# A change to a kernel

A Trainium2 kernel in Tile. Each change is traced through the code before it is run; then its result is given, and at the end why.

## The inputs

From the reference program:

~~~python
D_MODEL = 1024
BATCH = 1
SEQ = 512
DEPTH = 1
D_MIX = D_MODEL
W_CONF = D_MIX // 4
W_POOL = D_MIX // 4
W_SCONV = D_MIX // 4
W_ATTN = D_MIX - W_CONF - W_POOL - W_SCONV
CONF_WIDTH = 31
POOL_WINDOWS = (2, 4, 8, 16)
POOL_GROUP = W_POOL // len(POOL_WINDOWS)
SCONV_WIDTH = 3
ATTN_HEAD_DIM = 64
ATTN_HEADS = W_ATTN // ATTN_HEAD_DIM
ATTN_BLOCK = 128
SPLIT_SIZES = (W_CONF, W_CONF, W_POOL, W_SCONV, W_SCONV, W_SCONV, W_ATTN, W_ATTN, W_ATTN)
D_IN = sum(SPLIT_SIZES)
PEER_HEADS = 8
PEER_NKEYS = 128
PEER_EXPERTS = PEER_NKEYS * PEER_NKEYS
PEER_DKEY = 256
PEER_TOPK = 16
PEER_CHUNK = 128
DEEPNORM_ALPHA = (2 * DEPTH) ** 0.25
DEEPNORM_BETA = (8 * DEPTH) ** -0.25
LN_EPS = 1e-5
kernel_name = "hybrid_headgroup_peer_deepnorm"
_first_inputs = setup_inputs
_narrow_inputs = setup_inputs
~~~

The reference program's inputs, by name, type and shape:

~~~text
x: float32 [1, 512, 1024]
w_in: float32 [1, 1024, 2304]
conv_a_w: float32 [1, 31, 256]
conv_a_b: float32 [1, 256]
norm_a_g: float32 [1, 256]
norm_a_b: float32 [1, 256]
pool_w: float32 [1, 4, 64, 64]
pool_scale: float32 [1, 256]
conv_c_w: float32 [1, 3, 256]
w_out: float32 [1, 1024, 1024]
ln1_g: float32 [1, 1024]
ln1_b: float32 [1, 1024]
peer_wq: float32 [1, 1024, 2048]
peer_keys: float32 [1, 8, 2, 128, 128]
peer_u: float32 [1, 16384, 1024]
peer_v: float32 [1, 16384, 1024]
ln2_g: float32 [1, 1024]
ln2_b: float32 [1, 1024]
~~~

## The kernel

This version passes the check below. Parts that the changes do not touch are left out, as marked.

~~~python
from collections import deque
from contextlib import ExitStack
import numpy as np
import concourse.bass as bass
import concourse.tile as tile
from concourse import mybir
from concourse._compat import with_exitstack
F32 = mybir.dt.float32
FR = mybir.dt.float32r
F16 = mybir.dt.float16
BF = mybir.dt.bfloat16
I32 = mybir.dt.int32
U32 = mybir.dt.uint32
AF = mybir.ActivationFunctionType
OP = mybir.AluOpType
AX = mybir.AxisListType
PSUM = bass.MemoryType.PSUM
ALPHA = 2.0 ** 0.25
EPS = 1e-5
NEG = -1e30
T = 512
D = 1024
NI = 128
NB = T // 128
NH = 8
TOPK = 16
WINDOWS = (2, 4, 8, 16)
ROWLEN = [TOPK // (a + 1) for a in range(TOPK)]
START = np.concatenate([[0], np.cumsum(ROWLEN)[:-1]]).astype(np.float32)
NCAND = int(sum(ROWLEN))
ROWGROUPS = []
for _a in range(TOPK):
    if ROWGROUPS and ROWGROUPS[-1][2] == ROWLEN[_a]:
        ROWGROUPS[-1][1] += 1
    else:
        ROWGROUPS.append([_a, 1, ROWLEN[_a]])
SPT = 256
NU = SPT // 128
ND = T - SPT
GSCALE = 4096.0
SG = 32
TG = 512 // SG
NG = ND // TG
NQ = NI // SG
RB = 64
RAMP = 16
RFILL = 3
TFILL = (20, 12, 4, 2, 4)
NWARM = 11
GA = 3
NGAT = 8
EH = 16
SPW = (5, 3, 5)
SPB = (14, 30, 32)
GWIN = ((15, 31), (32, 62), (64, 94))
def constants():
    p = np.arange(128)
    ident = np.eye(128, dtype=np.float32)
    ntri = -(p[:, None] >= p[None, :]).astype(np.float32)
    mneg = (p[:, None] >= p[None, :]).astype(np.float32) * np.float32(NEG)
    nones = -np.ones((128, 128), np.float32)
    mean = np.full((128, 128), 1.0 / 256, np.float32)
    icnt = np.zeros((128, 2, 16), np.float32)
    for c in range(2):
        for h in range(2):
            icnt[64 * h:64 * h + 64, c, :] = 1.0 / np.minimum(np.arange(16) + 1, WINDOWS[2 * c + h])
    def rows(a):
        return np.broadcast_to(np.asarray(a, np.float32).reshape(1, -1), (128, np.size(a)))
    start = rows(np.repeat(START, TOPK))
    rank = rows(np.repeat(np.arange(TOPK), TOPK))
    dstart = rows(np.diff(START, prepend=0))
    iota = rows(np.repeat(np.arange(128), 4))
    parts = dict(ident=ident, ntri=ntri, mneg=mneg, nones=nones, mean=mean, icnt=icnt.reshape(128, 32),
                 dstart=dstart, start=start, rank=rank, iota=iota)
    where, o = {}, 0
    for k, a in parts.items():
        where[k] = (o, a.shape[1])
        o += a.shape[1]
    return np.ascontiguousarray(np.concatenate(list(parts.values()), axis=1)), where
CST, WHERE = constants()
NCS = WHERE["start"][0]
@with_exitstack
def hybrid_kernel(ctx, tc, cst, xT, x, w_in, conv_a, vec_a, pool_w, conv_c, w_out, ln,
                  wq, keysT, uT, u, v, out):
    nc = tc.nc
    act, dve, pe, pool, sp = nc.scalar, nc.vector, nc.tensor, nc.gpsimd, nc.sync
    ctx.enter_context(tc.manual_schedule())
    const = ctx.enter_context(tc.tile_pool(name="const", bufs=1))
    wts = ctx.enter_context(tc.tile_pool(name="wts", bufs=1))
    xtp = ctx.enter_context(tc.tile_pool(name="xtp", bufs=1))
    psw = ctx.enter_context(tc.tile_pool(name="psw", bufs=2, space=PSUM))
    dram = ctx.enter_context(tc.tile_pool(name="dram", bufs=1, space=bass.MemoryType.DRAM))
    def copy_act(o, i, scale=1.0):
        return act.activation(o, i, AF.Copy, scale=scale)
    def sub(o, a, b, eng=dve):
        eng.tensor_tensor(out=o, in0=a, in1=b, op=OP.subtract)
    def split(raw, hi, lo, eng=dve):
        copy_act(hi, raw)
        sub(lo, raw, hi.bitcast(F32), eng)
    def load_raw(src):
        raw = wts.tile([128, 8, 128], F32, name="wraw", bufs=3)
        sp.dma_start(raw, src)
        return raw
    def split_w(raw, eng=dve, where=wts, bufs=2):
        hi = where.tile([128, 8, 128], FR, name="whi", bufs=bufs)
        lo = where.tile([128, 8, 128], FR, name="wlo", bufs=bufs)
        split(raw, hi, lo, eng)
        return hi, lo
    def three_pass(ps, lhs, rhs, start, stop):
        (lh, ll), (rh, rl) = lhs, rhs
        pe.matmul(ps, lh, rh, start=start, stop=False)
        pe.matmul(ps, lh, rl, start=False, stop=False)
        pe.matmul(ps, ll, rh, start=False, stop=stop)
    def mm8(ps, w, xs, cols, ks=range(8)):
        for k in ks:
            three_pass(ps, (w[0][:, k, :], w[1][:, k, :]), (xs[0][:, k, cols], xs[1][:, k, cols]), k == 0, k == 7)
    ident = const.tile([128, 128], F32, name="ident")
    iota = const.tile([128, 128, 4], F16, name="iota")
    eps = const.tile([128, 1], F32, name="eps")
    one = const.tile([128, 1], F32, name="one")
    startc = const.tile([128, TOPK, TOPK], F16, name="startc")
    rankc = const.tile([128, TOPK, TOPK], F16, name="rankc")
    dstart = const.tile([128, TOPK], F32, name="dstart")
    i1T = const.tile([128, ND], F16, name="i1T")
    i2T = const.tile([128, ND], F16, name="i2T")
    gTh = const.tile([128, ND], F16, name="gTh")
    gTl = const.tile([128, ND], F16, name="gTl")
    x1Td = tuple(xtp.tile([128, 8, ND], FR, name=n) for n in ("x1Tdh", "x1Tdl"))
    x1s = [xtp.tile([128, D], F32, name=f"x1s{i}") for i in range(NU)]
    x1d = dram.tile([128, NB, D], F32, name="x1d")
    qctx = ctx.enter_context(ExitStack())
    qsp = qctx.enter_context(tc.tile_pool(name="qsp", bufs=2, side="right"))
    x1Ts = tuple(qsp.tile([128, 8, SPT], FR, name=n, bufs=1) for n in ("x1Tsh", "x1Tsl"))
    x1T = (x1Ts, x1Td)
    with ExitStack() as fctx:
        mx = fctx.enter_context(tc.tile_pool(name="mx", bufs=1))
        mixps = fctx.enter_context(ExitStack())
        fps = mixps.enter_context(tc.tile_pool(name="mps", bufs=1, space=PSUM))
        xh = mx.tile([128, 8, T], FR, name="bigh")
        xl = mx.tile([128, 8, T], FR, name="bigl")
        order = [2, 0, 12, 14, 16, 17, 3, 1, 13, 15, 4, 5, 10, 6, 11, 7, 8, 9]
        raws, splits = {}, {}
        def fetch(i):
            if i < len(order):
                raws[i] = load_raw(w_in[order[i]])
        def ready(i, eng=pool):
            if i in raws:
                splits[i] = split_w(raws.pop(i), eng)
        def ready_halves(i, eng):
            raw = raws.pop(i)
            splits[i] = [wts.tile([128, 8, 128], FR, name=n, bufs=2) for n in ("whi", "wlo")]
            for k in (slice(0, 4), slice(4, 8)):
                split(raw[:, k], *(t[:, k] for t in splits[i]), eng)
        xr = mx.tile([128, 8, T], F32, name="wo")
        def load_x(k):
            sp.dma_start(xr[:, k, :], xT[:, k, :])
        def split_x(k):
            split(xr[:, k, :], xh[:, k, :], xl[:, k, :])
        zero = mx.tile([128, T], BF, name="sp", bufs=1)
        dve.memset(zero, 0.0)
        wps = psw.tile([128, T], F32, name="w")
# ... lines 162 to 174 left out
        cva = mx.tile([128, 2, 31], F32, name="cva")
        sp.dma_start(cva, conv_a)
        va = mx.tile([128, 4, 2], F32, name="va")
        sp.dma_start(va, vec_a)
        cs = mx.tile([128, NCS], F32, name="cs")
        sp.dma_start(cs, cst[:, :NCS])
        cs2 = mx.tile([128, CST.shape[1] - NCS], F32, name="ab", bufs=1)
        sp.dma_start(cs2, cst[:, NCS:])
        cvc = mx.tile([128, 2, 3], F32, name="cvc")
        sp.dma_start(cvc, conv_c)
        pw = mx.tile([128, 2, 128], F32, name="pw")
        pool.memset(pw, 0.0)
        for g in range(4):
            h = 64 * (g % 2)
            sp.dma_start(pw[h:h + 64, g // 2, h:h + 64], pool_w[g])
        def cut(name):
            o, n = WHERE[name]
            return cs[:, o:o + n] if o < NCS else cs2[:, o - NCS:o - NCS + n]
        dve.memset(eps, EPS)
        dve.memset(one, 1.0)
        dve.tensor_copy(ident, cut("ident"))
        identb = mx.tile([128, 128], BF, name="identb")
        dve.tensor_copy(identb, cut("ident"))
        mneg = mx.tile([128, 128], BF, name="mneg")
# ... lines 199 to 202 left out
        dve.tensor_copy(dstart, cut("dstart"))
        ntri, nones, meanm = cut("ntri"), cut("nones"), cut("mean")
        tri = [mx.tile([128, 128], FR, name=n) for n in ("trir", "onesr")]
        for t, a in zip(tri, (ntri, nones)):
            dve.tensor_copy(t, a)
        icnt = cut("icnt").rearrange("p (c t) -> p c t", c=2)
        fills = deque()
        def soon(n, h):
            fills.insert(n, lambda: attn_p(h))
        def fill(n):
            for _ in range(n):
                if fills:
                    fills.popleft()()
        step = [0]
        begun = {}
        def begin(i):
            last = i == len(order) - 1
            ps = psw.tile([128, T], F32, name="w") if last else fps.tile([128, T], F32, name="b", bufs=3)
            mm8(ps, splits.pop(i), (xh, xl), slice(0, T))
            begun[i] = ps
        def project(n, consume):
            i = step[0]
            step[0] += 1
            if i not in begun:
                begin(i)
            ps = begun.pop(i)
            fetch(i + 3)
            fill(n)
            r = consume(ps)
            ready(i + 2)
            return r
        qT = mx.tile([128, 2, T], F32, name="qT")
        kvh = mx.tile([128, 4 * 2 * T + 64], F32, name="kvh")
# ... lines 236 to 238 left out
        def put(n, dst, c, scale=1.0):
            project(n, lambda ps: copy_act(dst[:, c, :], ps, scale=scale))
        def put_v(n, c):
            vT = mx.tile([128, T], F32, name="sg", bufs=2)
            project(n, lambda ps: copy_act(vT, ps))
            return vT
        def turn_v(c, vT):
            ps = psw.tile([128, NB, 128], F32, name="w")
            for b in range(NB):
                pe.transpose(ps[:, b, :], vT[:, 128 * b:128 * b + 128], ident)
            copy_act(vt[:, :, 128 * c:128 * c + 128], ps)
        OFF = [0, 512, 1024, 896]
        NK = [512, 384, 256, 128]
        att = {}
        def attn_z(h):
            c, hp = divmod(h, 2)
            rows = slice(64 * hp, 64 * hp + 64)
            z = fps.tile([128, 3 * 512], F32, name="z", bufs=1)
# ... lines 257 to 262 left out
            ab = mx.tile([128, 1280], F32, name="ab", bufs=1)
# ... lines 264 to 267 left out
        def attn_p(h):
            z, ab = att[h]
            s = mx.tile([128, 1280], F32, name="sp", bufs=1)
            dve.scalar_tensor_tensor(s, z[:, :1280], 0.0, ab, op0=OP.max, op1=OP.add)
            hi = mx.tile([128, 1280 - 128], FR, name="sh", bufs=1)
            lo = mx.tile([128, 1280 - 128], FR, name="ab", bufs=1)
            parts = [(s[:, :OFF[3]], slice(0, OFF[3])), (s[:, OFF[2]:1280], slice(OFF[3], 1280 - 128))]
            for raw, c in parts:
                copy_act(hi[:, c], raw)
            for raw, c in parts:
                sub(lo[:, c], raw, hi[:, c].bitcast(F32))
            att[h] = (z, s, hi, lo)
        def attn_s(h):
# ... lines 281 to 291 left out
            w = mx.tile([128, 1280], F32, name="ab", bufs=1)
            act.activation(w, z[:, :1280], AF.Exp)
            att[h] = w
        def attn_o(h):
# ... lines 296 to 298 left out
            if hp == 0:
                att["av"] = psw.tile([128, T], F32, name="w")
# ... lines 301 to 308 left out
        ua = mx.tile([128, 2, 30 + T], F32, name="ua")
        dve.memset(ua[:, :, :30], 0.0)
        hA = mx.tile([128, 2, T], F32, name="hA")
        def gate(n, c):
            sg = mx.tile([128, T], F32, name="sg", bufs=2)
            project(n, lambda ps: act.activation(sg, ps, AF.Sigmoid))
            return sg
        def times(dst, b):
            return lambda ps: dve.tensor_tensor(out=dst, in0=ps, in1=b, op=OP.mult)
        def value(n, c, sg):
            project(n, times(ua[:, c, 30:], sg))
            def tap(j):
                a = (hA, hB)[j % 2][:, c, :]
                src, w = ua[:, c, j:j + T], cva[:, c, j:j + 1]
                if j == 0:
                    dve.tensor_scalar(a, src, w, va[:, 0, c:c + 1], op0=OP.mult, op1=OP.add)
                elif j == 1:
                    dve.tensor_scalar(a, src, w, None, op0=OP.mult)
                else:
                    dve.scalar_tensor_tensor(a, src, w, a, op0=OP.mult, op1=OP.add)
# ... lines 329 to 331 left out
        ut = mx.tile([128, 2, 2 + T], F32, name="ut")
# ... lines 333 to 335 left out
        def short_value(n, c, g):
            project(n, times(ut[:, c, 2:], g))
            h = mx.tile([128, T], F32, name="h3", bufs=2)
            fills.append(lambda: dve.tensor_scalar(h, ut[:, c, 0:T], cvc[:, c, 0:1], None, op0=OP.mult))
            for j in range(1, 3):
                fills.append(lambda j=j: dve.scalar_tensor_tensor(h, ut[:, c, j:j + T], cvc[:, c, j:j + 1], h,
                                                                  op0=OP.mult, op1=OP.add))
            h3[c] = h
        def short_out(n, c):
            project(n, times(ut[:, c, 2:], h3[c]))
        L = 16 + T
        up, dn = slice(64, 128), slice(0, 64)
        pooled = mx.tile([128, 2, T], F32, name="pooled")
        def pool_in(n, c):
            p = mx.tile([128, L], F32, name="pp", bufs=2)
            pool.memset(p[:, :16], 0.0)
            project(n, lambda ps: copy_act(p[:, 16:], ps))
            sums = [kvh[:, 6 * T + L * i:6 * T + L * i + L] for i in range(2)]
            def dbl(dst, src, d, r):
                fills.append(lambda: dve.tensor_copy(dst[r, :d], src[r, :d]))
                fills.append(lambda: dve.tensor_tensor(out=dst[r, d:], in0=src[r, d:], in1=src[r, :L - d], op=OP.add))
            def finish(r, s, w):
                t16 = mx.tile([128, 16], F32, name="t16", bufs=2)
                fills.append(lambda: dve.scalar_tensor_tensor(pooled[r, c, 16:], s[r, 32:], 1.0 / w, p[r, 32:],
                                                              op0=OP.mult, op1=OP.subtract))
                fills.append(lambda: dve.tensor_tensor(out=t16[r], in0=s[r, 16:32], in1=icnt[r, c, :], op=OP.mult))
                fills.append(lambda: sub(pooled[r, c, :16], t16[r], p[r, 16:32]))
# ... lines 363 to 373 left out
        def pool_mix(c):
            pm = fps.tile([128, T], F32, name="b", bufs=3)
            pe.matmul(pm, pw[:, c, :], pooled[:, c, :], start=True, stop=True)
            act.activation(pooled[:, c, :], pm, AF.Copy, scale=va[:, 3, c:c + 1])
        wo = [mx.tile([128, 8, 512], F32, name=n) for n in ("wo", "wo1")]
# ... lines 379 to 418 left out
        pm = fps.tile([128, T], F32, name="b", bufs=3)
        for c in range(2):
            pe.matmul(pm, meanm, hA[:, c, :], start=c == 0, stop=c == 1)
        sq = [mx.tile([128, T], F32, name="sg", bufs=2) for c in range(2)]
# ... lines 423 to 425 left out
        ysp, wsp = {}, {}
        def y_split(k, y, hi, lo, eng=dve):
            copy_act(hi, y)
            sub(lo, y, hi.bitcast(F32), eng)
            ysp[k] = (hi, lo)
        def wo_split(k, eng=dve):
            raw = wo[0][:, k:k + 2, :]
            tiles = [wts.tile([128, 8, 128], FR, name=n, bufs=2).rearrange("p a c -> p (a c)").rearrange(
                "p (k c) -> p k c", k=2) for n in ("whi", "wlo")]
            split(raw, *tiles, eng)
            for i in range(2):
                wsp[k + i] = [t[:, i, :] for t in tiles]
        short_out(0, 0)
        attn_o(3)
        ylo = mx.tile([128, 2, T], FR, name="sh", bufs=1)
        for c in range(2):
            y_split(6 + c, qT[:, c, :], mx.tile([128, T], FR, name="pp", bufs=2), ylo[:, c, :], pool)
# ... lines 443 to 445 left out
        pv = fps.tile([128, T], F32, name="b", bufs=3)
        for c in range(2):
            pe.matmul(pv, meanm, sq[c], start=c == 0, stop=c == 1)
        rs = mx.tile([128, T], F32, name="h3", bufs=2)
        act.activation(rs, pv, AF.Sqrt, bias=eps)
        dve.reciprocal(rs, rs)
        short_out(0, 1)
        yh = mx.tile([128, 8, T], FR, name="bigh")
        ylo = mx.tile([128, 2, T], FR, name="ua")
# ... lines 455 to 461 left out
        fps = qctx.enter_context(tc.tile_pool(name="fps", bufs=1, space=PSUM))
        xb = mx.tile([128, 4, D], F32, name="bigl")
        lnr = [mx.tile([128, D], F32, name=n, bufs=1) for n in ("ab", "sp")]
# ... lines 465 to 472 left out
        first = [fps.tile([128, 512], F32, name="b", bufs=6) for _ in range(NB)]
        def mix_first(k):
            for b in range(NB):
                s = slice(128 * b, 128 * b + 128)
                three_pass(first[b], [y[:, s] for y in ysp[k]], wsp[k], k == korder[0], k == korder[-1])
        st = [mx.tile([128, 2, 6], F32, name="st", bufs=4) for _ in range(NB)]
        def add_half(b, hf, ps):
            cc = slice(512 * hf, 512 * hf + 512)
            r = xb[:, b, cc]
            dve.scalar_tensor_tensor(r, r, ALPHA, ps, op0=OP.mult, op1=OP.add)
            dve.bn_stats(st[b][:, hf, :], r)
# ... lines 484 to 490 left out
        for c in range(2):
            y_split(c, hA[:, c, :], yh[:, 4 + c, :], mx.tile([128, T], FR, name="sg", bufs=2))
# ... lines 493 to 495 left out
        wh = mx.tile([128, 8, 512], FR, name="kvh")
        wl = mx.tile([128, 8, 512], FR, name="wo")
# ... lines 498 to 504 left out
        def mix_second(b):
            s = slice(128 * b, 128 * b + 128)
            ps = fps.tile([128, 512], F32, name="b", bufs=6)
            for i, k in enumerate(korder):
                three_pass(ps, [y[:, s] for y in ysp[k]], (wh[:, k, :], wl[:, k, :]), i == 0, i == 7)
            add_half(b, 1, ps)
            mvs[b] = mx.tile([128, 2], F32, name="mv", bufs=2)
            dve.bn_aggr(mvs[b], st[b].rearrange("p a b -> p (a b)"))
        def mix_norm(b):
            r, mv = xb[:, b, :], mvs.pop(b)
            sd = mx.tile([128, 1], F32, name="sd", bufs=2)
            act.activation(sd, mv[:, 1:2], AF.Sqrt, bias=eps)
            dve.scalar_tensor_tensor(r, r, mv[:, 0:1], lnr[0], op0=OP.subtract, op1=OP.mult)
            dve.reciprocal(sd, sd)
            x1 = x1s[b] if b < NU else r
            dve.scalar_tensor_tensor(x1, r, sd, lnr[1], op0=OP.mult, op1=OP.add)
            x1t[b] = x1
        def turn_x(b):
            x1 = x1t.pop(b)
            for q in range(2):
                ps = fps.tile([128, 4, 128], F32, name="b", bufs=6)
# ... lines 526 to 535 left out
        def q_half(h, hf):
            if hf == 0:
                hq[h] = fps.tile([128, T], F32, name="b", bufs=6)
            cc = slice(256 * hf, 256 * hf + 256)
            mm8(hq[h][:, cc], hw[h], x1T[hf], slice(0, 256))
# ... lines 541 to 549 left out
    mp = ctx.enter_context(tc.tile_pool(name="mp", bufs=1))
    ring = mp.tile([128, RB, ND], F32, name="ring")
    idxs = [mp.tile([128, 128], I32, name=f"idx{i}") for i in range(NU)]
    gss = [mp.tile([128, 128], F32, name=f"gs{i}") for i in range(NU)]
    idxT = mp.tile([128, SPT], I32, name="idxT")
    usplit, uraw, gl = {}, {}, {}
    ucount = [0, 0]
    def u_load(b):
        while ucount[0] <= min(b, NI - 1):
            uraw[ucount[0]] = load_raw(uT[ucount[0]])
            ucount[0] += 1
    def u_split(b, eng=dve, *where):
        while ucount[1] <= min(b, NI - 1):
            usplit[ucount[1]] = split_w(uraw.pop(ucount[1]), eng, *where)
            ucount[1] += 1
    def h_part(b, ps, ks):
        mm8(ps, usplit[b], x1Td, slice(0, ND), ks)
        if ks[-1] == 7:
            usplit.pop(b)
            if b < RAMP:
                gl[b] = ring[:, SG + b, :]
            else:
                gl[b] = mp.tile([128, ND], F32, name="gl", bufs=2)
            act.activation(gl[b], ps, AF.Gelu_apprx_tanh)
    def h_psum():
        return psw.tile([128, 512], F32, name="w")[:, :ND]
    def h_block(b):
        h_part(b, h_psum(), range(8))
    ramp = [0, None, 0]
    extra = set()
    def ramp_split(*where):
        if ucount[1] < RAMP:
            u_load(ucount[1])
            u_split(ucount[1], pool, *where)
            u_load(ucount[1])
    def ramp_owed(n):
        while n and ramp[2]:
            ramp_split()
            ramp[2] -= 1
            n -= 1
    def ramp_fill(n, keep=False):
        for _ in range(n):
            b, k = divmod(ramp[0], 8)
            if b == ucount[1]:
                return
            if k == 0:
                ramp[1] = h_psum()
            h_part(b, ramp[1], [k])
            ramp[0] += 1
            if k == 7 and b not in extra:
                ramp[2] += 1
                if not keep:
                    ramp_owed(9)
    with ExitStack() as rctx:
        rt = rctx.enter_context(tc.tile_pool(name="rt", bufs=1, side="right"))
        keys = {}
        def keys_load(hp):
            if hp < 16:
                keys[hp] = rt.tile([128, 128], F32, name="keys", bufs=3)
                sp.dma_start(keys[hp], keysT[:, hp, :])
        for hp in range(3):
            keys_load(hp)
        bsA = rt.tile([128, NB, NH, TOPK], F32, name="bsA")
        i1A = rt.tile([128, NB, NH, TOPK], F32, name="i1A")
        i2A = rt.tile([128, NB, NH, TOPK], F32, name="i2A")
        pkz = [rt.tile([128, NB, TOPK + 1], F32, name=f"pkz{i}") for i in range(2)]
        i2z = [rt.tile([128, NB, TOPK + 1], F32, name=f"i2z{i}") for i in range(2)]
# ... lines 617 to 619 left out
        def scores(hp, q):
            ps = fps.tile([128, NB, 128], F32, name="b", bufs=6)
            for b in range(NB):
                pe.matmul(ps[:, b, :], q[:, 128 * b:128 * b + 128], keys[hp], start=True, stop=True)
            keys_load(hp + 3)
            sc = rt.tile([128, NB, 128], F32, name="sc", bufs=3)
            copy_act(sc, ps)
            return sc
        def top16(val, idx, src):
            for r8 in range(2):
                s8 = slice(8 * r8, 8 * r8 + 8)
                for b in range(NB):
                    dve.max(val[:, b, s8], src[:, b, :])
                for b in range(NB):
                    dve.max_index(idx[:, b, s8], val[:, b, s8], src[:, b, :])
                if r8 == 0:
                    for b in range(NB):
                        dve.match_replace(src[:, b, :], val[:, b, s8], src[:, b, :], -3e38)
        def route_a(hp, sc):
            h, half = divmod(hp, 2)
            if half == 0:
                tops[h] = (rt.tile([128, 2, NB, TOPK], F32, name="s_top", bufs=2),
                           rt.tile([128, 2, NB, TOPK], U32, name="i_top", bufs=2))
            s_top, i_top = tops[h]
            top16(s_top[:, half], i_top[:, half], sc)
            if half == 0:
                pool.tensor_scalar(pkz[h % 2][:, :, 1:], i_top[:, 0], 64.0, None, op0=OP.mult)
            else:
                pool.tensor_copy(i2z[h % 2][:, :, 1:], i_top[:, 1])
        def route_b(h):
            s_top, i_top = tops.pop(h)
            dl = rt.tile([128, 2, NB, TOPK], F32, name="dl", bufs=2)
            cand = rt.tile([128, NB, NCAND], F32, name="cand", bufs=2)
# ... lines 653 to 662 left out
        def lookup(val, table, delta, dt=F32):
            ge = rt.tile([128, NB, TOPK, TOPK], F16, name="ge", bufs=2)
            dve.tensor_tensor(out=ge, in0=val[:, :, None, :].to_broadcast([128, NB, TOPK, TOPK]),
                              in1=table[:, None].to_broadcast([128, NB, TOPK, TOPK]), op=OP.is_ge)
            pr = rt.tile([128, NB, TOPK, TOPK], dt, name="pr", bufs=2)
            pool.tensor_tensor(out=pr, in0=ge, in1=delta[:, :, :, None].to_broadcast([128, NB, TOPK, TOPK]), op=OP.mult)
            return pr
        def add_up(dst, pr):
            with nc.allow_low_precision(reason="whole numbers below 2**14"):
                dve.tensor_reduce(out=dst, in_=pr.rearrange("p t a s -> p t s a"), axis=AX.X, op=OP.add)
        def add_half(dst, pr):
            n = TOPK // 2
            while n:
                o = pr[:, :, :n] if n > 1 else dst[:, :, None]
                dve.tensor_tensor(out=o, in0=pr[:, :, :n], in1=pr[:, :, n:2 * n], op=OP.add)
                n //= 2
        def route_c(h, dl, cand):
            pos = rt.tile([128, NB, TOPK], U32, name="pos", bufs=2)
            top16(bsA[:, :, h, :], pos, cand)
            pf = rt.tile([128, NB, TOPK], F16, name="pf", bufs=2)
            dve.tensor_copy(pf, pos)
            return dl, pf, lookup(pf, startc, dl[:, 0])
        def route_d(h, dl, pf, pr):
            pki = rt.tile([128, NB, TOPK], I32, name="pki", bufs=2)
            add_up(pki, pr)
            sti = rt.tile([128, NB, TOPK], I32, name="sti", bufs=2)
            dve.tensor_scalar(sti, pki, 63, None, op0=OP.bitwise_and)
            i1i = rt.tile([128, NB, TOPK], I32, name="i1i", bufs=2)
            dve.tensor_scalar(i1i, pki, 6, None, op0=OP.logical_shift_right)
            bf = rt.tile([128, NB, TOPK], F16, name="bf", bufs=2)
            sub(bf, pf, sti)
            pool.tensor_copy(i1A[:, :, h, :], i1i)
            return lookup(bf, rankc, dl[:, 1], F16)
        def route_e(h, pr):
            add_half(i2A[:, :, h, :], pr)
        def wq_load(hp):
            if hp < 16:
                hraw[hp] = load_raw(wq[hp])
        def wq_split(hp):
            if hp < 16:
                hw[hp] = split_w(hraw.pop(hp), pool, rt, 3)
        def q_proj(hp):
            ps = fps.tile([128, T], F32, name="b", bufs=6)
            w = hw.pop(hp)
            for hf in range(2):
                mm8(ps[:, 256 * hf:256 * hf + 256], w, x1T[hf], slice(0, 256))
            q = rt.tile([128, T], F32, name="qs", bufs=2)
            copy_act(q, ps)
            return q
        def ramp_more(hp):
            if hp >= 14:
                extra.add(ucount[1])
                ramp_split(rt, 3)
            if hp < 16:
                ramp_fill(RFILL)
        sc, state, qs = {}, {}, {}
        for h in hps:
            q_half(h, 1)
            qs[h] = rt.tile([128, T], F32, name="qs", bufs=2)
# ... lines 722 to 726 left out
        for hp in hps:
            sc[hp] = scores(hp, qs.pop(hp))
        wq_split(3)
        ramp_split()
        route_a(0, sc.pop(0))
        for hp in range(2, 17):
            wq_split(hp + 2)
# ... lines 734 to 738 left out
            if hp > 2:
                ramp_more(hp)
            route_a(hp - 1, sc.pop(hp - 1))
            if hp < 16:
                sc[hp] = scores(hp, q)
            if hp % 2 == 0:
                h = hp // 2
                state[h - 1] = route_b(h - 1)
                if h > 1:
                    state[h - 2] = route_d(h - 2, *state[h - 2])
            else:
                h = hp // 2
                if h > 1:
                    route_e(h - 2, state.pop(h - 2))
                state[h - 1] = route_c(h - 1, *state[h - 1])
        ramp_fill(TFILL[0], True)
        gm = rt.tile([128, NB, 128], F32, name="sc", bufs=3)
# ... lines 756 to 758 left out
        sm = rt.tile([128, NB * NH], F32, name="sm")
        i1v = i1A.rearrange("p t h k -> p t (h k)")
        i2v = i2A.rearrange("p t h k -> p t (h k)")
        def turn(src):
            ps = fps.tile([128, T], F32, name="b", bufs=6)
            for b in range(SPT // 128, NB):
                pe.transpose(ps[:, 128 * b:128 * b + 128], src[:, b, :], ident)
            return ps[:, SPT:]
        state[7] = route_c(7, *state[7])
        ramp_fill(TFILL[1], True)
        ramp_owed(1)
        route_e(6, state.pop(6))
        sub(gh, bsv, bsv[:, :, 0:1].to_broadcast(every))
        act.activation(gh, gh, AF.Exp)
        state[7] = route_d(7, *state[7])
        ramp_owed(1)
        ramp_fill(TFILL[2], True)
        dve.tensor_reduce(out=sm, in_=gh, axis=AX.X, op=OP.add)
        dve.reciprocal(sm, sm)
        dve.tensor_tensor(out=gh, in0=gh, in1=sm[:, :, None].to_broadcast(every), op=OP.mult)
        ramp_owed(1)
        copy_act(i1T, turn(i1v))
        route_e(7, state.pop(7))
        gps = turn(gm)
        gf = rt.tile([128, NB, 128], F32, name="sc", bufs=3).rearrange("p t n -> p (t n)")[:, :ND]
        copy_act(gf, gps, scale=GSCALE)
        copy_act(gTh, gf)
        sub(gTl, gf, gTh)
# ... lines 787 to 790 left out
        ef = rt.tile([128, NU, 128], F32, name="ef")
        dve.scalar_tensor_tensor(ef, i1v[:, :NU, :], 128.0, i2v[:, :NU, :], op0=OP.mult, op1=OP.add)
        eps_ = fps.tile([128, T], F32, name="b", bufs=6)
# ... lines 794 to 799 left out
    def g_hot(q, tg, where, bufs):
        s = slice(tg * TG, tg * TG + TG)
        n4 = TG // 4
        def four(t):
            return t[:, s].rearrange("p (g f) -> p g f", f=4)[:, :, None, :]
        B = where.tile([128, n4, 128, 4], F16, name="ohB", bufs=bufs)
        A = where.tile([128, n4, SG, 4], F16, name="ohA", bufs=bufs)
        Ag = where.tile([128, n4, 2 * SG, 4], F16, name="ohAg", bufs=bufs)
        every = [128, n4, SG, 4]
        def hot_a():
            dve.tensor_tensor(out=A, in0=four(i1T).to_broadcast(every),
                              in1=iota[:, None, SG * q:SG * q + SG, :].to_broadcast(every), op=OP.is_equal)
        def hot_h():
            dve.tensor_tensor(out=Ag[:, :, :SG, :], in0=A, in1=four(gTh).to_broadcast(every), op=OP.mult)
        def hot_l():
            dve.tensor_tensor(out=Ag[:, :, SG:, :], in0=A, in1=four(gTl).to_broadcast(every), op=OP.mult)
        def hot_b():
            dve.tensor_tensor(out=B, in0=four(i2T).to_broadcast([128, n4, 128, 4]),
                              in1=iota[:, None].to_broadcast([128, n4, 128, 4]), op=OP.is_equal)
        return (hot_b, hot_a, hot_h, hot_l), (q, tg, B, Ag)
    def ring_parts(q):
        i = 0
        while i < SG:
            slot = (SG * q + i) % RB
            n = min(SG - i, RB - slot)
            yield i, slot, n
            i += n
    def g_token(q, tg, B, Ag, ps, t):
        g, f = divmod(t, 4)
        pe.matmul(ps[:, t, :], B[:, g, :, f], Ag[:, g, :SG, f], start=True, stop=False)
        pe.matmul(ps[:, t, :], B[:, g, :, f], Ag[:, g, SG:, f], start=False, stop=True)
    def g_out(q, tg, ps):
        for i, slot, n in ring_parts(q):
            copy_act(ring[:, slot:slot + n, tg * TG:tg * TG + TG].rearrange("p s t -> p t s"), ps[:, :, i:i + n])
    vraw, vsp, A2, af = {}, {}, {}, {}
    def v_load(b):
        if b < NI:
            vraw[b] = load_raw(v[128 * b:128 * b + 128, :].rearrange("p (a c) -> p a c", a=8))
    def v_split(b, eng=dve):
        if b < NI:
            if b < NI - 1:
                vh, vl = [mp2.tile([128, D], FR, name=n, bufs=2) for n in ("vh", "vl")]
            else:
                vh, vl = [wts.tile([128, 8, 128], FR, name=n, bufs=2).rearrange("p a c -> p (a c)") for n in ("whi", "wlo")]
            split(vraw.pop(b).rearrange("p a c -> p (a c)"), vh, vl, eng)
            vsp[b] = (vh, vl)
    def a_mul(b):
        if b < NI:
            af[b] = mp2.tile([128, ND], F32, name="af", bufs=2)
            dve.scalar_tensor_tensor(af[b], gl.pop(b), 1.0 / GSCALE, ring[:, b % RB, :], op0=OP.mult, op1=OP.mult)
    def a_high(b):
        if b < NI:
            A2[b] = mp2.tile([128, 2 * ND], FR, name="A2", bufs=2)
            copy_act(A2[b][:, :ND], af[b])
    def a_low(b):
        if b < NI:
            sub(A2[b][:, ND:], af.pop(b), A2[b][:, :ND].bitcast(F32))
    with tc.tile_pool(name="gps", bufs=4, space=PSUM) as gps, tc.tile_pool(name="gsb", bufs=1) as gsb:
        ahead = deque()
        NGH = 8 * RAMP - ramp[0] - 6
        for tg in range(NG + GA):
            if tg < NG:
                make, mm = g_hot(0, tg, gsb, GA + 1)
                for f in make:
                    f()
                ahead.append(mm)
            if tg == NG - 3:
                v_load(0)
                v_load(1)
            if tg >= GA:
                mm = ahead.popleft()
                ps = gps.tile([128, TG, SG], F32, name="g")
                for t in range(TG):
                    g_token(*mm, ps, t)
                g_out(*mm[:2], ps)
                ramp_fill((tg - GA + 1) * NGH // NG - (tg - GA) * NGH // NG)
    mp2 = ctx.enter_context(tc.tile_pool(name="mp2", bufs=1))
    dots = mp2.tile([128, 128], F32, name="dots")
    coef = mp2.tile([128, 128], F32, name="coef")
    coefT = mp2.tile([128, 4, 32], F32, name="coefT")
    expand = mp2.tile([128, 4, EH, 32], F32, name="expand")
    pacc = ctx.enter_context(tc.tile_pool(name="pacc", bufs=1, space=PSUM))
    tiles = [(t0, [pacc.tile([128, 512], F32, name=f"acc{t0}_{hf}") for hf in range(2)]) for t0 in range(SPT, T, 128)]
    facc = [pacc.tile([128, 512], F32, name=f"facc{hf}") for hf in range(2)]
    hbank, gbank = [psw.tile([128, 512], F32, name="w") for _ in range(2)]
    gats, gq, sparse = {}, deque(), deque()
    held = [0]
    def pull():
        while gq and held[0] < NGAT:
            kind, i, j = gq.popleft()
            t = mp2.tile([128, D], F32, name="gat", bufs=NGAT)
            table, idx = (u, idxs[i][:, j:j + 1]) if kind == "u" else (v, idxT[:, 128 * i + j:128 * i + j + 1])
            pool.indirect_dma_start(out=t, out_offset=None, in_=table,
                                    in_offset=bass.IndirectOffsetOnAxis(ap=idx, axis=0))
            gats[kind, i, j] = t
            held[0] += 1
    def sparse_u(i, j):
        t = gats.pop(("u", i, j))
        dve.scalar_tensor_tensor(t, t, 1.0, x1s[i], op0=OP.mult, op1=OP.mult, accum_out=dots[:, j:j + 1])
        held[0] -= 1
    def sparse_act(i):
        act.activation(coef, dots, AF.Gelu_apprx_tanh)
        dve.tensor_tensor(out=coef, in0=coef, in1=gss[i], op=OP.mult)
    def sparse_turn():
        ps = hbank[:, 256:384]
        pe.transpose(ps, coef, ident)
        copy_act(coefT.rearrange("p a b -> p (a b)"), ps)
    def sparse_expand(k):
        pool.memset(expand, 0.0)
        flat = expand.rearrange("p a b c -> p a (b c)")
        copy_act(flat[:, :, EH * k:EH * k + 33 * (EH - 1) + 1:33], coefT[:, :, EH * k:EH * k + EH])
    def sparse_v(i, r):
        ts = [gats.pop(("v", i, 32 * j + r)) for j in range(4)]
        for hf in range(2):
            for j in range(4):
                pe.matmul(facc[hf][32 * j:32 * j + 32, :], expand[:, j, r % EH, :], ts[j][:, 512 * hf:512 * hf + 512],
                          start=r == 0, stop=r == 31)
        held[0] -= 4
    fin = {}
    def finish_a(key, f, x1):
        fs = mp2.tile([128, 4], F32, name="fs", bufs=4)
        sums, mean, sd = fs[:, 0:2], fs[:, 2:3], fs[:, 3:4]
        for hf in range(2):
            cc = slice(512 * hf, 512 * hf + 512)
            dve.scalar_tensor_tensor(x1[:, cc], x1[:, cc], ALPHA, f[hf], op0=OP.mult, op1=OP.add,
                                     accum_out=sums[:, hf:hf + 1])
        dve.tensor_scalar(mean, sums[:, 0:1], sums[:, 1:2], -1.0 / D, op0=OP.add, op1=OP.mult)
        junk = mp2.tile([128, D], BF, name="junk", bufs=1)
        act.activation(junk, x1, AF.Square, bias=mean, accum_out=sd)
        fin[key] = (x1, mean, sd)
    def finish_s(key):
        sd = fin[key][-1]
        act.activation(sd, sd, AF.Sqrt, scale=1.0 / D, bias=eps)
    def finish_b(key):
        r, mean, sd = fin[key]
        dve.scalar_tensor_tensor(r, r, mean, lnp[0], op0=OP.add, op1=OP.mult)
    def finish_r(key):
        r, mean, sd = fin[key]
        dve.reciprocal(sd, sd)
    def finish_c(key, halves=(0, 1)):
        r, mean, sd = fin[key]
        for hf in halves:
            cc = slice(512 * hf, 512 * hf + 512)
            dve.scalar_tensor_tensor(r[:, cc], r[:, cc], sd, lnp[1][:, cc], op0=OP.mult, op1=OP.add)
            sp.dma_start(out[key:key + 128, cc], r[:, cc])
    def finish_d(key, halves=(0, 1)):
        r, mean, sd = fin[key]
        cc = slice(512 * halves[0], 512 * halves[-1] + 512)
        copy_act(r[:, cc], r[:, cc], scale=sd)
        for hf in halves:
            cc = slice(512 * hf, 512 * hf + 512)
            pool.tensor_tensor(out=r[:, cc], in0=r[:, cc], in1=lnp[1][:, cc], op=OP.add)
            sp.dma_start(out[key:key + 128, cc], r[:, cc])
    def add_u(i, j):
        gq.append(("u", i, j))
        sparse.append((1, lambda: sparse_u(i, j)))
    def add_v(i, r):
        for j in range(4):
            gq.append(("v", i, 32 * j + r))
        sparse.append((4, lambda: sparse_v(i, r)))
        if r == EH - 1:
            sparse.append((0, lambda: sparse_expand(1)))
    def add_act(i):
        sparse.append((0, lambda: sparse_act(i)))
    def add_turn():
        sparse.append((0, sparse_turn))
        sparse.append((0, lambda: sparse_expand(0)))
    for j in range(128):
        add_u(0, j)
# ... lines 969 to 973 left out
            add_turn()
        add_v(0, k)
    add_act(1)
    sparse.append((0, lambda: finish_a(0, facc, x1s[0])))
    for k in range(32):
        if k == 0:
            add_turn()
        add_v(1, k)
    sparse.append((0, lambda: finish_a(128, facc, x1s[1])))
    debt = [0]
    def work(n):
        debt[0] += n
        while sparse and debt[0] > 0:
            used, f = sparse.popleft()
            f()
            debt[0] -= used
            pull()
    quota = [SPW[0]] * SPB[0] + [SPW[1]] * (SPB[1] - SPB[0]) + [SPW[2]] * (SPB[2] - SPB[1])
    done, last = sum(quota), NI - 6 - len(quota)
    for i in range(last):
        quota.append((512 - done) * (i + 1) // last - (512 - done) * i // last)
    pull()
    v_split(0)
    a_mul(0)
    a_high(0)
    a_low(0)
    ramp_fill(100)
    groups = deque((q, tg) for q in range(1, NQ) for tg in range(NG))
    hot, ready_g, cur = deque(), deque(), [None, None, 0]
    def hot_next():
        if groups:
            make, mm = g_hot(*groups.popleft(), mp2, 2)
            hot.extend((mm[:2], f) for f in make)
            ready_g.append(mm)
    def hot_work(n):
        for _ in range(n):
            if hot:
                hot.popleft()[1]()
    owed = [0]
    def g_step():
        if owed[0] <= 0:
            return
        owed[0] -= 1
        if cur[0] is None:
            cur[0], cur[1], cur[2] = ready_g.popleft(), gbank.rearrange("p (t s) -> p t s", s=SG), 0
            while hot and hot[0][0] == cur[0][:2]:
                hot_work(1)
        g_token(*cur[0], cur[1], cur[2])
        cur[2] += 1
        if cur[2] == TG:
            g_out(*cur[0][:2], cur[1])
            cur[0] = None
            hot_next()
    window = {}
    for q, (lo, hi) in enumerate(GWIN, 1):
        for i in range(lo, hi):
            window[i] = ND * (i - lo + 1) // (hi - lo) - ND * (i - lo) // (hi - lo)
    def v_tile(b, i, slots):
        (vh, vl), a = vsp[b], A2[b]
        t0, acc = tiles[i]
        c = t0 - SPT
        lhs = (a[:, c:c + 128], a[:, ND + c:ND + c + 128])
        for hf in range(2):
            cc = slice(512 * hf, 512 * hf + 512)
            rhs = (vh[:, cc], vl[:, cc])
            for p, (x, y) in enumerate(((0, 0), (0, 1), (1, 0))):
                pe.matmul(acc[hf], lhs[x], rhs[y], start=b == 0 and p == 0, stop=b == NI - 1 and p == 2)
                slots()
    def h_run(b, slots):
        ps = hbank[:, :ND]
        (wh, wl) = usplit.pop(b)
        for k in range(8):
            for p, (w, x) in enumerate(((wh, 0), (wh, 1), (wl, 0))):
                pe.matmul(ps, w[:, k, :], x1Td[x][:, k, :], start=k == 0 and p == 0, stop=k == 7 and p == 2)
                slots()
        gl[b] = mp2.tile([128, ND], F32, name="gl", bufs=2)
        act.activation(gl[b], ps, AF.Gelu_apprx_tanh)
    hot_next()
    hot_next()
    for b in range(NI - 2):
        run_h = RAMP <= b + 1 < NI - 1
        n = window.get(b, 0)
        total = 36 if run_h else 12
        seen = [0, 0]
        def slots():
            seen[0] += 1
            k = n * seen[0] // total
            while seen[1] < k:
                seen[1] += 1
                owed[0] += 1
                g_step()
        if b + 2 >= RAMP:
            u_split(b + 2)
            u_load(b + 4)
        if not run_h:
            a_mul(b + 1)
        v_split(b + 1)
        v_load(b + 2)
        if n:
            hot_work(2)
        if b < len(quota):
            work(quota[b])
        if run_h:
            h_run(b + 1, slots)
            a_mul(b + 1)
        a_high(b + 1)
        if b == NI - 3:
            h_run(NI - 1, lambda: None)
        for i in range(len(tiles)):
            v_tile(b, i, slots)
            if i == 0:
                a_low(b + 1)
                if n:
                    hot_work(2)
        if b == NI - 6:
            work(1000)
    lnp = []
    for i in range(2):
        t = wts.tile([128, 8, 128], F32, name="wraw", bufs=3).rearrange("p a c -> p (a c)")
        sp.dma_start(t, ln[2 + i:3 + i, :].to_broadcast([128, D]))
        lnp.append(t)
    xres = []
    for i in range(len(tiles)):
        t = mp2.tile([128, D], F32, name="gat", bufs=NGAT)
        sp.dma_start(t, x1d[:, tiles[i][0] // 128, :])
        xres.append(t)
    a_mul(NI - 1)
    v_split(NI - 1)
    a_high(NI - 1)
    a_low(NI - 1)
    for key in (0, 128):
        finish_s(key)
        finish_b(key)
        finish_r(key)
        finish_d(key)
    t1, t2 = [t for t, acc in tiles]
    for i in range(2):
        for b in (NI - 2, NI - 1):
            v_tile(b, i, lambda: None)
        finish_a(tiles[i][0], tiles[i][1], xres[i])
        finish_s(tiles[i][0])
        finish_b(tiles[i][0])
    finish_r(t1)
    finish_c(t1, (1,))
    finish_d(t1, (0,))
    finish_r(t2)
    finish_c(t2)
def layout(inp):
# ... lines 1122 to 1132 left out
    r["w_out"] = g["w_out"][0]
    r["ln"] = np.concatenate([g[n] for n in ("ln1_g", "ln1_b", "ln2_g", "ln2_b")])
    r["wq"] = g["peer_wq"][0].reshape(8, 128, 16, 128).transpose(2, 1, 0, 3)
    r["keysT"] = g["peer_keys"][0].reshape(16, 128, 128).transpose(2, 0, 1)
    r["uT"] = g["peer_u"][0].reshape(128, 128, 8, 128).transpose(0, 3, 2, 1)
    r["u"] = g["peer_u"][0]
    r["v"] = g["peer_v"][0]
    return {k: np.ascontiguousarray(a) for k, a in r.items()}
def kernel(**inputs):
    import concourse.bacc as bacc
    from concourse.bass_utils import run_bass_kernel_spmd
    arrays = layout(inputs)
    nc = bacc.Bacc("TRN2", target_bir_lowering=False, num_devices=1)
    args = [nc.dram_tensor(f"in_{n}", a.shape, mybir.dt.from_np(a.dtype), kind="ExternalInput").ap()
            for n, a in arrays.items()]
    args.append(nc.dram_tensor("out_0", (T, D), F32, kind="ExternalOutput").ap())
    with tile.TileContext(nc) as tc:
        hybrid_kernel(tc, *args)
    r = run_bass_kernel_spmd(nc, [{f"in_{n}": a for n, a in arrays.items()}], core_ids=[0])
    return r.results[0]["out_0"].reshape(1, T, D)
~~~

## The check

Each version is built for the chip and then run in the instruction-level simulator with its race detector on. The run must end, and the outputs must be finite and agree with the reference within bounds. A version can fail by a data race, a semaphore race, a deadlock, NaN or inf, wrong values, a read of memory that it has not written, or a refusal by the build. The simulator fills memory that was never written with NaN and refuses most reads of bytes that still belong to an earlier tile. Tile gives a tile its slot at its first write; tiles of one tag take their slots in the order in which the code first writes them, while other ready work may be reordered; a deadlock over slots is found when the kernel is built. The race detector takes semaphore waits and drains, with what follows from them, as order. Queue order serves between TensorE's matmuls and transposes, except in the row-tile case below; on another engine it does not order a compute instruction's write after an earlier compute instruction's read, whatever the distance. It also counts as data races, when nothing orders them, two engines on one PSUM bank and 32-partition quadrant, reads included; two matmuls from different row tiles of one tiling mode into one bank and quadrant; and two Pool instructions in which different Q7 cores both read or both write the same 16 partitions, the cores being counted from each operand's start partition. A wait on an engine's compute instruction covers its earlier compute instructions. Most reads of SBUF or PSUM bytes last written under another tensor's name are refused, padding included.

## Change 1, to the kernel above

~~~diff
--- before.py
+++ after.py
@@ -42,17 +42,18 @@
 TG = 512 // SG
 NG = ND // TG
 NQ = NI // SG
-RB = 64
+RB = 56
 RAMP = 16
 RFILL = 3
 TFILL = (20, 12, 4, 2, 4)
 NWARM = 11
 GA = 3
-NGAT = 8
+NGAT = 9
 EH = 16
-SPW = (5, 3, 5)
-SPB = (14, 30, 32)
-GWIN = ((15, 31), (32, 62), (64, 94))
+NRAW = 3
+GWIN = ((14, 31), (38, 62), (70, 94))
+QUOTA = ((14, 5), (31, 3))
+GLAST = 6
 def constants():
     p = np.arange(128)
     ident = np.eye(128, dtype=np.float32)
@@ -98,7 +99,7 @@
         copy_act(hi, raw)
         sub(lo, raw, hi.bitcast(F32), eng)
     def load_raw(src):
-        raw = wts.tile([128, 8, 128], F32, name="wraw", bufs=3)
+        raw = wts.tile([128, 8, 128], F32, name="wraw", bufs=NRAW)
         sp.dma_start(raw, src)
         return raw
     def split_w(raw, eng=dve, where=wts, bufs=2):
@@ -834,7 +835,12 @@
     vraw, vsp, A2, af = {}, {}, {}, {}
     def v_load(b):
         if b < NI:
-            vraw[b] = load_raw(v[128 * b:128 * b + 128, :].rearrange("p (a c) -> p a c", a=8))
+            src = v[128 * b:128 * b + 128, :].rearrange("p (a c) -> p a c", a=8)
+            if b < 2:
+                vraw[b] = load_raw(src)
+            else:
+                vraw[b] = mp2.tile([128, 8, 128], F32, name="vraw", bufs=2)
+                sp.dma_start(vraw[b], src)
     def v_split(b, eng=dve):
         if b < NI:
             if b < NI - 1:
@@ -924,8 +930,7 @@
             dve.scalar_tensor_tensor(x1[:, cc], x1[:, cc], ALPHA, f[hf], op0=OP.mult, op1=OP.add,
                                      accum_out=sums[:, hf:hf + 1])
         dve.tensor_scalar(mean, sums[:, 0:1], sums[:, 1:2], -1.0 / D, op0=OP.add, op1=OP.mult)
-        junk = mp2.tile([128, D], BF, name="junk", bufs=1)
-        act.activation(junk, x1, AF.Square, bias=mean, accum_out=sd)
+        act.activation(spare(), x1, AF.Square, bias=mean, accum_out=sd)
         fin[key] = (x1, mean, sd)
     def finish_s(key):
         sd = fin[key][-1]
@@ -980,54 +985,57 @@
             add_turn()
         add_v(1, k)
     sparse.append((0, lambda: finish_a(128, facc, x1s[1])))
-    debt = [0]
-    def work(n):
-        debt[0] += n
+    def spare():
+        return mp2.tile([128, D], F32, name="gat", bufs=NGAT)
+    lnp = []
+    def ln_load():
+        for i in range(2):
+            t = spare()
+            sp.dma_start(t, ln[2 + i:3 + i, :].to_broadcast([128, D]))
+            lnp.append(t)
+    sparse.append((0, ln_load))
+    for f in (finish_s, finish_b, finish_r, finish_d):
+        for key in (0, 128):
+            sparse.append((1, lambda f=f, key=key: f(key)))
+    quota = []
+    for end, n in QUOTA:
+        quota += [n] * (end - len(quota))
+    done, last = sum(quota), NI - GLAST - len(quota)
+    for i in range(last):
+        quota.append((512 - done) * (i + 1) // last - (512 - done) * i // last)
+    quota += [4] * (NI - len(quota))
+    debt = [0, 0, 0]
+    def work(b, share):
+        if b >= len(quota):
+            return
+        if debt[2] != b:
+            debt[1], debt[2] = 0, b
+        n = int(quota[b] * share + 1e-6)
+        debt[0] += n - debt[1]
+        debt[1] = n
         while sparse and debt[0] > 0:
             used, f = sparse.popleft()
             f()
             debt[0] -= used
             pull()
-    quota = [SPW[0]] * SPB[0] + [SPW[1]] * (SPB[1] - SPB[0]) + [SPW[2]] * (SPB[2] - SPB[1])
-    done, last = sum(quota), NI - 6 - len(quota)
-    for i in range(last):
-        quota.append((512 - done) * (i + 1) // last - (512 - done) * i // last)
     pull()
+    v_load(2)
     v_split(0)
     a_mul(0)
     a_high(0)
     a_low(0)
     ramp_fill(100)
-    groups = deque((q, tg) for q in range(1, NQ) for tg in range(NG))
-    hot, ready_g, cur = deque(), deque(), [None, None, 0]
-    def hot_next():
-        if groups:
-            make, mm = g_hot(*groups.popleft(), mp2, 2)
-            hot.extend((mm[:2], f) for f in make)
-            ready_g.append(mm)
-    def hot_work(n):
-        for _ in range(n):
-            if hot:
-                hot.popleft()[1]()
-    owed = [0]
-    def g_step():
-        if owed[0] <= 0:
-            return
-        owed[0] -= 1
-        if cur[0] is None:
-            cur[0], cur[1], cur[2] = ready_g.popleft(), gbank.rearrange("p (t s) -> p t s", s=SG), 0
-            while hot and hot[0][0] == cur[0][:2]:
-                hot_work(1)
-        g_token(*cur[0], cur[1], cur[2])
-        cur[2] += 1
-        if cur[2] == TG:
-            g_out(*cur[0][:2], cur[1])
-            cur[0] = None
-            hot_next()
-    window = {}
+    plan = {}
     for q, (lo, hi) in enumerate(GWIN, 1):
-        for i in range(lo, hi):
-            window[i] = ND * (i - lo + 1) // (hi - lo) - ND * (i - lo) // (hi - lo)
+        for tg in range(NG):
+            plan.setdefault(lo + (hi - lo) * tg // NG, []).append((q, tg))
+    ready_g, filled = {}, []
+    def hot_all(b):
+        for q, tg in plan.get(b, ()):
+            make, mm = g_hot(q, tg, mp2, 2)
+            for f in make:
+                f()
+            ready_g[b] = mm
     def v_tile(b, i, slots):
         (vh, vl), a = vsp[b], A2[b]
         t0, acc = tiles[i]
@@ -1048,64 +1056,57 @@
                 slots()
         gl[b] = mp2.tile([128, ND], F32, name="gl", bufs=2)
         act.activation(gl[b], ps, AF.Gelu_apprx_tanh)
-    hot_next()
-    hot_next()
+    hot_all(0)
     for b in range(NI - 2):
         run_h = RAMP <= b + 1 < NI - 1
-        n = window.get(b, 0)
+        mm = ready_g.pop(b, None)
         total = 36 if run_h else 12
+        wait = 6 if run_h else 2
         seen = [0, 0]
+        gps = gbank.rearrange("p (t s) -> p t s", s=SG)
         def slots():
+            if not mm:
+                return
             seen[0] += 1
-            k = n * seen[0] // total
+            k = TG * max(seen[0] - wait, 0) // (total - wait)
             while seen[1] < k:
+                g_token(*mm, gps, seen[1])
                 seen[1] += 1
-                owed[0] += 1
-                g_step()
         if b + 2 >= RAMP:
             u_split(b + 2)
             u_load(b + 4)
-        if not run_h:
-            a_mul(b + 1)
+        work(b, 0.25)
         v_split(b + 1)
-        v_load(b + 2)
-        if n:
-            hot_work(2)
-        if b < len(quota):
-            work(quota[b])
+        v_load(b + 3)
+        if filled:
+            g_out(*filled.pop()[:2], gps)
+        work(b, 0.5)
+        hot_all(b + 1)
         if run_h:
             h_run(b + 1, slots)
-            a_mul(b + 1)
+        work(b, 0.75)
+        a_mul(b + 1)
         a_high(b + 1)
+        work(b, 1.0)
         if b == NI - 3:
             h_run(NI - 1, lambda: None)
         for i in range(len(tiles)):
             v_tile(b, i, slots)
             if i == 0:
                 a_low(b + 1)
-                if n:
-                    hot_work(2)
-        if b == NI - 6:
-            work(1000)
-    lnp = []
-    for i in range(2):
-        t = wts.tile([128, 8, 128], F32, name="wraw", bufs=3).rearrange("p a c -> p (a c)")
-        sp.dma_start(t, ln[2 + i:3 + i, :].to_broadcast([128, D]))
-        lnp.append(t)
+        if mm:
+            filled.append(mm)
+    while sparse:
+        sparse.popleft()[1]()
     xres = []
     for i in range(len(tiles)):
-        t = mp2.tile([128, D], F32, name="gat", bufs=NGAT)
+        t = spare()
         sp.dma_start(t, x1d[:, tiles[i][0] // 128, :])
         xres.append(t)
     a_mul(NI - 1)
     v_split(NI - 1)
     a_high(NI - 1)
     a_low(NI - 1)
-    for key in (0, 128):
-        finish_s(key)
-        finish_b(key)
-        finish_r(key)
-        finish_d(key)
     t1, t2 = [t for t, acc in tiles]
     for i in range(2):
         for b in (NI - 2, NI - 1):
~~~

### Trace

**Step 1. Hunks in order.**
- Constants: `RB` 64→56, `NGAT` 8→9, `NRAW` = 3, new `GWIN`, `QUOTA`, `GLAST`.
- `load_raw` uses `NRAW`; its count stays 3.
- `v_load` puts blocks from 2 on into a new tag "vraw" of `mp2`, bufs 2.
- `finish_a` drops "junk"; its Square writes `spare()`, a tile of tag "gat".
- `spare` and `ln_load` are new. The s/b/r/d finishes of the sparse rows become queue items, and `work(b, share)` replaces `work(n)`.
- `plan`, `hot_all`, `ready_g` and `filled` replace `groups`, `hot`, `owed` and `window`. They touch ohB/ohA/ohAg, `gbank` and `ring`.
- The loop gets four `work` calls, `v_load(b + 3)` and a delayed `g_out`. The tail drains `sparse` and takes `xres` from `spare()`.

**Step 2. Ring of 56.** Is a slot overwritten before its reader? A group planned at p is made in iteration p-1, multiplied in p, and copied out in p+1 by `if filled: g_out(...)`.
- q=1: p = 14 + 17*tg//16 = 14, 15, ..., 29, so copies run in 15..30. `ring_parts(1)` gives slots 32..55, then 0..7. `gl` of blocks 0..15 sits in slots 32..47, and `a_mul(15)` is issued in iteration 14. Block 32 is first read in iteration 31.
- q=2: p = 38, 39, 41, ..., 60, with copies in 39..61 into slots 8..39. `a_mul(39)` is in iteration 38, and block 64 is read in 63.
- q=3: p = 70..92, with copies in 71..93 into slots 40..55 and 0..15. Slot 15 held block 71, read in iteration 70. Block 96 is read in 95.

No two groups share a p, so `ready_g[b]` is not overwritten. The ring closes.

**Step 3. The `slots` count.** With `run_h` there are 24 calls in `h_run` and 12 in the two `v_tile`s, 36 in all. k = 16*(36-6)//30 = 16 at the last call. At b=14 `run_h` is false, and 16*(12-2)//10 = 16. All 16 tokens are written before `filled.append(mm)`. The next group's matmuls wait for the ACT read of `gbank`, a dependency that Tile tracks. Each token is a closed pair with `start=True`, so one pair's bit clearing harms no other finished column. Closed.

**Step 4. One-hot tiles, bufs 2.** `hot_all(b + 1)` is issued before group b's tokens. It takes the slot of group b-1, whose tokens were all issued in iteration b-1. No circle.

**Step 5. v loads.** `v_load(2)` precedes the loop. Iteration 0 splits block 1 (from wraw) and loads 3 beside 2. Iteration 1 splits 2, then loads 4. Iteration 124 loads 127, which the tail splits. At most two are live. Blocks 0 and 1 keep wraw, because `mp2` does not exist yet at that point. Closed.

**Step 6. Space.** Per partition in the main loop, by printed tiles:
- const: 4,736 with small tiles padded to 32.
- wts: 12,288 + 16,384 = 28,672.
- xtp: 16,384 + 8,192 = 24,576.
- mp: 57,344 + 3,072 + 2,048 = 62,464.
- mp2: 1,536 for dots, coef and coefT; 8,192 expand; 16,384 vh/vl; 2,048 af; 4,096 A2; 36,864 gat; 128 fs; 14,336 one-hots; 8,192 vraw. Sum 91,776.

The total is 212,224. The Trainium skill's SBUF page gives about 208 KiB, about 212,800 bytes, as usable. The room left is about 600 bytes. It fits by the printed tiles, though narrowly.

**Step 7. The "gat" slots.** `pull` is unchanged: `while gq and held[0] < NGAT`. It now fills nine slots out of `bufs=NGAT`, also nine. `spare()` does not touch `held`. Is a slot left for it?

- At the call of `finish_a(0, ...)`: the queue runs the u rows and v rows of tile 0 and the u rows of tile 1, then `sparse_act(1)`, then `finish_a(0)`. Part of the filling is left out, but `sparse_act(1)` needs the tile-1 dots, and the 512 of `quota` matches four times 128. The only gathers left are v of tile 1, 128 of them.
- After `sparse_v(0, 31)`, `held[0] -= 4` and `pull()` raises it back to 9. After `sparse_act(1)`, `pull()` finds 9 again. All nine slots belong to ("v", 1, ...) tiles already written by their gathers.
- `act.activation(spare(), x1, AF.Square, ...)` is then a tenth tile. Its first write needs one of those nine released.

**Step 8. Who releases one?** Only `sparse_v(1, r)` reads them. The first is r=0, and its matmuls read `expand[:, j, 0, :]`. That comes from `sparse_turn`, where `copy_act(coefT...)` is on ScalarE, and from `sparse_expand(0)`, where `copy_act(flat...)` is on ScalarE too. Both are queued after `finish_a(0)`. So Square waits for PE's `sparse_v(1, 0)`, which waits for two ScalarE copies behind Square. The Trainium skill's PSUM page makes ScalarE's queue strict FIFO, so the copies cannot pass Square once it is issued. The circle closes if ScalarE keeps code order.

Could the builder place the copies first? They do not depend on Square's output, so a free reordering could break the circle. The kernel enters `tc.manual_schedule()`, which points to code order. The `held` guard on gathers fits that reading as well, but the printed lines do not settle it.

**Step 9. Other uses of `spare`.** `finish_a(128)` comes after `sparse_v(1, 31)` with `gq` empty and `held` 0. `ln_load` takes two slots, `xres` two, and the late junk tiles two. Six are under nine. These close.

**Step 10. The moved finishes.** `ln_load` is queued before `finish_b` and `finish_d`, so `lnp` is filled first. `finish_a(128)` precedes `finish_s(128)`. The quota has 14*5 + 17*3 = 121, then 91 entries up to 512, then six 4s. Whatever remains is drained by `while sparse`. `sparse_turn` writes `hbank[:, 256:384]` only between complete `h_run` groups, since no `work` call lies inside one. `gl` with bufs 2 keeps `a_mul(b + 1)` after each `h_run`, and `h_run(127)` comes after gl[126] is popped. Closed.

**Step 11. Weighing.** Ring, windows, loads and finishes hold. The one fault is the tenth "gat" tile in `finish_a(0)`, with nine unread gathers holding every slot and the copies that their readers need behind it on ScalarE. In code order it is certain, and the build would report it as a deadlock over slots. Only a reordering of the two expand copies ahead of Square would let it pass. The forecast is a deadlock, with a pass as the remaining possibility.

Verdict before the run: it deadlocks (chance of passing: 32 in 100).

### Result

The version deadlocked.

~~~text
DeadlockException: Deadlock detected!
Tile gat_13225 (needed by I-13226, InstActivation from kernel.py::933) is waiting for a slot of tag 'gat' (without tag= or offset=, a tile's tag is its name) of pool 'mp2' (bufs=9); all of that tag's slots are held by gat_12968, gat_13051, gat_13060, gat_13084, gat_13095, gat_13158, gat_13162, gat_13166, gat_13170.
Tile vraw_13340 (needed by I-13341, InstDMACopy from kernel.py::843) is waiting for a slot of tag 'vraw' (without tag= or offset=, a tile's tag is its name) of pool 'mp2' (bufs=2); all of that tag's slots are held by vraw_13092, vraw_13215.
If the tiles on a line above must be live at the same time, raise bufs= for their tag or give some of them another tag.
  line 1150, in kernel: with tile.TileContext(nc) as tc:
~~~

## Trying a fix

Steps 7 and 8: gat_13225 is the Square's `spare()` at line 933, and the nine holders are the second tile's v gathers. vraw_13340 follows, because the split freeing vraw_13092 queues behind that Square. `pull` must leave one slot until the Square is issued.

~~~diff
--- before.py
+++ after.py
@@ -921,5 +921,5 @@
                 pe.matmul(facc[hf][32 * j:32 * j + 32, :], expand[:, j, r % EH, :], ts[j][:, 512 * hf:512 * hf + 512],
                           start=r == 0, stop=r == 31)
-        held[0] -= 4
+        held[0] -= 3 if (i, r) == (0, 31) else 4
     fin = {}
     def finish_a(key, f, x1):
@@ -932,4 +932,5 @@
         dve.tensor_scalar(mean, sums[:, 0:1], sums[:, 1:2], -1.0 / D, op0=OP.add, op1=OP.mult)
         act.activation(spare(), x1, AF.Square, bias=mean, accum_out=sd)
+        held[0] -= key == 0
         fin[key] = (x1, mean, sd)
     def finish_s(key):
~~~

After `sparse_v(0, 31)`, eight gathers plus one reserved count make nine, so the Square gets the ninth slot. `finish_a(0)` then returns the count, and the next gather waits only for earlier work. No bytes are added. Later, `gq` is empty and six extra tiles fit in nine. The risk is a fault in the new loop order that the deadlock hid; a pass is the likelier outcome. Chance of passing: 82 in 100.

The patched version passed the check.

The pass confirms that one reserved slot clears the deadlock; the patched version was not run on a chip. That the nine holders are all v gathers of tile 1 rests on left-out lines. The patch cures the fault. It gives up one gather ahead, from `sparse_v(0, 31)` until the Square. By the printed lines a bound of `NGAT - 1` in `pull` would serve too, at the price of the ninth gather throughout; it was not run.

## Why change 1 failed

The rule is the message's: a tile needs a free slot of its tag. A tile that no count includes can wait for readers queued behind its own first write. Before the change the Square had its own "junk" tag, and eight gathers filled eight "gat" slots, so neither waited on the other's slots.

On a chip. The build stops while the instructions are being ordered, so no program exists and nothing reaches a chip.

The trace in hindsight. The forecast was right, by the right cause. Steps 7 and 8 decided it, and both hold.

Recounted and right: the total of 212,224 bytes in step 6, the ring windows in step 2, 16 tokens in step 3, and in step 10 a sum of 121, then 91 entries up to 512. In step 6 the 2,048 bytes of "gl" stand under `mp`, while `h_run` takes them from `mp2`; the total does not change. The six tiles counted in step 9 and in the fix leave out the one that the Square of `finish_a(128)` takes; with it there are seven, which also fit in nine.

Step 7 rested partly on the left-out filling of the queue. Step 8 left open whether the builder would place the expand copies ahead of the Square; the message settles that it does not. That step 6 fits is shown by the patched version, which passed with the same `NGAT` and `RB`.

To carry over. When a scratch tile moves into a tag that a prefetcher fills up to `bufs`, check that the prefetcher's count includes it; otherwise check whether the readers of the prefetched tiles depend on work queued behind the scratch write.
